# A change to a kernel

A Trainium2 kernel in raw Bass. Each change is traced through the code before it is run; then its result is given, and at the end why.

## The inputs

From the reference program:

~~~python
D_MODEL = 1024
BATCH = 1
SEQ = 256
DEPTH = 2
LRU_WIDTH = 512
LRU_BLOCKS = 8
LRU_BLOCK = LRU_WIDTH // LRU_BLOCKS
LRU_C = 8.0
CONV_WIDTH = 4
RWKV_HEADS = 8
RWKV_HEAD = 64
RWKV_WIDTH = RWKV_HEADS * RWKV_HEAD
W_LORA = 64
A_LORA = 64
G_LORA = 128
LN_X_EPS = 1e-5 * RWKV_HEAD
MLSTM_HEADS = 8
MLSTM_HEAD = 128
MLSTM_WIDTH = MLSTM_HEADS * MLSTM_HEAD
MLSTM_CHUNK = 128
D_FF = 2816
N_EXPERTS = 8
TOP_K = 2
EXPERT_BLOCK = 256
RMS_EPS = 1e-6
EVEN_IN = 2 * LRU_WIDTH + 3 * RWKV_WIDTH + W_LORA + A_LORA + G_LORA
ODD_IN = 2 * MLSTM_WIDTH + 2 * MLSTM_HEADS
kernel_name = 'hybrid_rglru_rwkv7_mlstm_moe'
~~~

The reference program's inputs, by name, type and shape:

~~~text
x: float32 [1, 256, 1024]
l0_norm_mix: float32 [1024]
l0_w_in: float32 [1024, 2816]
l0_conv_w: float32 [4, 512]
l0_conv_b: float32 [512]
l0_gate_a_w: float32 [8, 64, 64]
l0_gate_a_b: float32 [512]
l0_gate_x_w: float32 [8, 64, 64]
l0_gate_x_b: float32 [512]
l0_lru_lambda: float32 [512]
l0_shift_mu: float32 [1792]
l0_w0: float32 [512]
l0_w_up: float32 [64, 512]
l0_a0: float32 [512]
l0_a_up: float32 [64, 512]
l0_g_up: float32 [128, 512]
l0_k_k: float32 [512]
l0_k_a: float32 [512]
l0_r_k: float32 [8, 64]
l0_ln_x_w: float32 [512]
l0_ln_x_b: float32 [512]
l0_w_out: float32 [1024, 1024]
l0_norm_ffn: float32 [1024]
l0_ffn_w1: float32 [1024, 2816]
l0_ffn_w3: float32 [1024, 2816]
l0_ffn_w2: float32 [2816, 1024]
l1_norm_mix: float32 [1024]
l1_w_in: float32 [1024, 2064]
l1_conv_w: float32 [4, 1024]
l1_conv_b: float32 [1024]
l1_wq: float32 [8, 128, 128]
l1_wk: float32 [8, 128, 128]
l1_wv: float32 [8, 128, 128]
l1_ig_b: float32 [8]
l1_fg_b: float32 [8]
l1_mh_norm_w: float32 [1024]
l1_w_out: float32 [1024, 1024]
l1_norm_ffn: float32 [1024]
l1_router: float32 [1024, 8]
l1_moe_w1: float32 [8, 1024, 2816]
l1_moe_w3: float32 [8, 1024, 2816]
l1_moe_w2: float32 [8, 2816, 1024]
final_norm: float32 [1024]
~~~

## The kernel

This version passes the check below. Parts that the changes do not touch are left out, as marked.

~~~python
from contextlib import ExitStack
import numpy as np
import concourse.bass as bass
from concourse import mybir
ALU = mybir.AluOpType
ACT = mybir.ActivationFunctionType
AX = mybir.AxisListType
F32 = mybir.dt.float32
I32 = mybir.dt.int32
U32 = mybir.dt.uint32
U8 = mybir.dt.uint8
P = 128
T = 256
D = 1024
KD = D // P
CH = T // P
# ... lines 17 to 21 left out
NPROD = 7
P1, P6, P5, P7, P4, P2, P3 = range(1, NPROD + 1)
E = 8
HD = 64
# ... lines 26 to 29 left out
SLOTS = 96
# ... lines 31 to 34 left out
STAGES = 2 * E
UNITS = STAGES * KD
PAIRED = E * NB
USLOTS = 10
# ... lines 39 to 42 left out
SMALL = (1, 4, 7)
SMALL_CAP = 64
ORDER = [7] + [SMALL.index(p) if p in SMALL else len(SMALL) + [q for q in range(1, E) if q not in SMALL].index(p) for p in range(1, E)]
# ... lines 46 to 52 left out
    VECS[_name] = NV
    NV += _n
EPS, MEAN_D, ONES, BLK, IDENT, BLKM, SU, FLOOR, IOTA, ROWS = [2 * (i > 0) + P * (i - (i > 0)) for i in range(10)]
MASKS, LOW, EYE = ROWS + P, ROWS + 2 * P, ROWS + 2 * P + (LV - 1) * L
MEANS, PICK = EYE + L, EYE + L + 32
TOK, QUARTER, SIDE, EVEN, ODD, SPARE6, SPARE7 = [PICK + 32 + i for i in (0, 2, 3, 4, 5, 6, 7)]
# ... lines 59 to 65 stand in the diff
    c[:, IDENT:IDENT + P] = s == t
    c[:, BLK:BLK + P] = s // HD == t // HD
    c[:, ONES:ONES + P] = 1.0
    c[:, MEAN_D:MEAN_D + P] = 1.0 / D
    c[:, BLKM:BLKM + P] = (s // HD == t // HD) / HD
    c[:, SU:SU + P] = s < t
    c[:, FLOOR:FLOOR + P] = np.where(s <= t, 0.0, 1000.0)
    c[:, IOTA:IOTA + P] = t
# ... lines 74 to 77 left out
    c[:, SHORT:SHORT + E] = [32.0 * (p in SMALL) for p in range(E)]
    c[:, CAPS:CAPS + E] = [SMALL_CAP if p in SMALL else SLOTS for p in range(E)]
    c[:, MEANS + 8] = 1.0 / D
    c[:, PICK:PICK + 32] = s % 32 == np.arange(32)[None, :]
    p = np.arange(P)
    c[:, TOK], c[:, TOK + 1] = p + 1, p + 1 + P
    c[:, QUARTER], c[:, SIDE] = p // 32, p // 64
    c[:, EVEN], c[:, ODD] = (p // 32) % 2 == 0, (p // 32) % 2 == 1
    c[:, SPARE6] = 8 * T
    c[:, SPARE7] = 16 * T
    c[:, EPS] = 1e-6
    c[:, EPS + 1] = 1e-5 * HD
    s, t = s % L, np.arange(L)[None, :]
    c[:, MASKS:MASKS + L] = s < t
    c[:, MASKS + L:MASKS + 2 * L] = s <= t
# ... lines 93 to 100 left out
def hybrid_rglru_rwkv7_mlstm_moe(nc, A, out):
    ctx = ExitStack()
    with ctx:
        def sb(name, shape, dt=F32):
            return ctx.enter_context(nc.sbuf_tensor(name, shape, dt))
        def sem(name):
            return ctx.enter_context(nc.semaphore(name))
        REG = RS * D
        W = sb("W", [P, 3 * REG + D])
# ... lines 110 to 114 left out
        S = sb("S", [P, SLOT9 + 8 * QN])
        cf = sb("cf", [P, NCONST])
        lm = sb("lm", [P, 2 * L], U8)
        vec = sb("vec", [P, NV])
        misc = sb("misc", [P, 96])
        rs = W[:, RC + RS * D:RC + RS * D + T]
        ps = ctx.enter_context(nc.psum_tensor("ps", [P, 8, 512], F32))
        def view(buf, start, pattern, /, **dims):
            n = 1
            for v in dims.values():
                n *= v
            return buf[:, start:start + n].rearrange(pattern, **dims)
        def col(name, j):
            return vec[:, VECS[name] + j:VECS[name] + j + 1]
        def con(at, rows=slice(0, P), n=P):
            return cf[rows, at:at + n]
        WIN_BLOCKS = [(20, 2), (12, 2), (14, 2), (8, 4), (0, 4), (16, 4), (4, 4)]
        win = []
        at = RA
# ... lines 134 to 142 left out
        at = 0
# ... lines 144 to 216 left out
        at = 0
# ... lines 218 to 231 left out
        row = S[0:8, at0:at0 + 10 * T].rearrange("p (n t) -> p n t", n=10)
# ... lines 233 to 236 left out
        at = 0
# ... lines 238 to 243 left out
        SG = view(S, take(E * T), "p (e t) -> p e t", e=E, t=T)
        OH = view(S, take(CH * E * SLOTS), "p (c e s) -> p c e s", c=CH, e=E, s=SLOTS)
        xtok = xn[:, :, :].rearrange("p (c k) t -> p c (k t)", c=CH)
        xsc = x[:, :, :].rearrange("p (c k) t -> p c (k t)", c=CH)
        xback = view(S, SLOT9, "p (c n) -> p c n", c=CH, n=D)
        rowsel = S[:, at - CH * E * SLOTS:at - CH * E * SLOTS + E * SLOTS].rearrange("p (b s) -> p b s", s=32)
        xmv = SG[:, :, :].rearrange("p (c e) t -> p c (e t)", c=CH)
        landed, turned = SG[:, 0:3, :].rearrange("p e t -> p (e t)"), SG[:, 3:6, :].rearrange("p e t -> p (e t)")
        UN = 2 * 4 * QN
        assert at <= PAIR6 + 2 * D <= PAIR4
        slots = [W[:, UN * i:UN * (i + 1)] for i in range(9)] + [S[:, SLOT9:SLOT9 + UN]]
        w13 = [slot.rearrange("p (w q n) -> p w q n", w=2, q=4, n=QN) for slot in slots]
        xg_over = view(W, UN * OVER_SLOTS, "p (e k s) -> p e k s", e=E, k=KD, s=SLOTS)
# ... lines 257 to 260 left out
        ye = W[:, at1:at1 + D]
        rt = W[:, at1 + D:at1 + D + 128].rearrange("p (n e) -> p n e", n=16)
        wrt = view(W, at1 + D - KD * 32, "p (k e) -> p k e", k=KD, e=32)
        parts = dmat[:, 0, 0:T]
# ... lines 265 to 276 stand in the diff
        gidx = sb("gidx", [P, 24], U32)
        chosen_expert = sb("chosen_expert", [1, E], I32)
        srt = hidT[:, :, :, :].rearrange("p b t n -> p (b t n)")
        old4, new4 = [srt[:, i:i + 32].rearrange("p (a e) -> p a e", a=4) for i in (0, 32)]
        key, rank, place = [srt[:, i:i + 8] for i in (64, 72, 80)]
# ... lines 282 to 289 stand in the diff
        in_d = [sem(f"in_d{i}") for i in range(7)] + [in_x]
        in_win = in_d[0:7]
        in_wo0 = sem("in_wo0")
        in_u = [sem(f"in_u{i}") for i in range(9)] + [in_late]
        in_f13, in_f2 = in_u[0:3], in_u[3:7]
        U_BASE, D_BASE = [4, 4, 3, 1, 1, 1, 1, 0, 0, 3], 1
        in_xm, in_z, in_qkv, in_wo1, in_rt, in_wrt = sem("in_xm"), sem("in_z"), sem("in_qkv"), sem("in_wo1"), sem("in_rt"), sem("in_wrt")
        stored = sem("stored")
        in_x2, in_win2, in_small0 = in_xm, in_z, in_wo1
        in_m, IM0 = in_con, 32
        in_xr, XR0 = in_xm, 32
        dve_seq, act_seq, pool_seq = sem("dve_seq"), sem("act_seq"), sem("pool_seq")
        sq_done, mean_done, root_done, xn_done = sem("sq_done"), sem("mean_done"), sem("root_done"), sem("xn_done")
        zeroed, sum_done = sem("zeroed"), sem("sum_done")
        proj, part, mixed, lgact = sem("proj"), sem("part"), sem("mixed"), sem("lgact")
        omm_done, lora_act, kk_sq, kk_sum, kk_root, kk_ready = [sem(n) for n in
            ("omm_done", "lora_act", "kk_sq", "kk_sum", "kk_root", "kk_ready")]
        z_done, sg_done, am_done, a_done, g_done, g_out, cum_done, e_done = [sem(n) for n in
            ("z_done", "sg_done", "am_done", "a_done", "g_done", "g_out", "cum_done", "e_done")]
        lam_exp, sp4_done, lgelu = sem("lam_exp"), sem("sp4_done"), sem("lgelu")
        conv0, lgate, lgate_out, lth, lroot, y_lru = [sem(n) for n in
            ("conv0", "lgate", "lgate_out", "lth", "lroot", "y_lru")]
        ops_done, tr_done, tr_out, pair_done, pair_out, xt_init, m_raw, low_done, scaled = [sem(n) for n in
            ("ops_done", "tr_done", "tr_out", "pair_done", "pair_out", "xt_init", "m_raw", "low_done", "scaled")]
        bonus_out = sem("bonus_out")
        zmm, zcp, xmm, xcp = sem("zmm"), sem("zcp"), sem("xmm"), sem("xcp")
        nv_done, nv_out, u_done, u_out, st_done, st_out, y_done, y_out = [sem(n) for n in
            ("nv_done", "nv_out", "u_done", "u_out", "st_done", "st_out", "y_done", "y_out")]
        ln_mm, ln_c, ln_sq, ln_root, bonus_mm, y_rw = [sem(n) for n in
            ("ln_mm", "ln_c", "ln_sq", "ln_root", "bonus_mm", "y_rw")]
        wo_done, res_done = sem("wo_done"), sem("res_done")
# ... lines 321 to 323 left out
        up_done, silu_done, hid_done, prod = [sem(n) for n in ("up_done", "silu_done", "hid_done", "prod")]
        xw_done, raw_out, tw_done = sem("xw_done"), sem("raw_out"), sem("tw_done")
# ... lines 326 to 332 left out
        gt_done, p1, rows_in, row_m, rows_done, gtr_done, gtok_out = [sem(n) for n in
            ("gt_done", "p1", "rows_in", "row_m", "rows_done", "gtr_done", "gtok_out")]
        xm_out, z_out, conv1, xc_done, qkv_done, qk_out, kv_out = [sem(n) for n in
            ("xm_out", "z_out", "conv1", "xc_done", "qkv_done", "qk_out", "kv_out")]
        kq_done, dlog_done, exp_done, sT_done, nd_done, nd_out = [sem(n) for n in
            ("kq_done", "dlog_done", "exp_done", "sT_done", "nd_done", "nd_out")]
        rden_done, rms_done, yt_done, ytr_done, y1_done = [sem(n) for n in
            ("rden_done", "rms_done", "yt_done", "ytr_done", "y1_done")]
        wrt_done, parts_out, ms_out = sem("wrt_done"), sem("parts_out"), sem("ms_out")
        lg_done, tk_done, tk_out, rt_exp_in, rt_exp, sel_done, pos_done, count_out, slots_done, flag_done = [sem(n) for n in
            ("lg_done", "tk_done", "tk_out", "rt_exp_in", "rt_exp", "sel_done", "pos_done", "count_out", "slots_done", "flag_done")]
        count_done = sem("count_done")
# ... lines 345 to 351 stand in the diff
        in_wf, WF0 = in_wo0, 16
# ... lines 353 to 359 stand in the diff
            s = unit_slot(n, u)
            before = U_BASE[s]
            for m in range(n):
                before += len([v for v in range(UNITS) if unit_slot(m, v) == s])
            return 16 * (before + u // (OVER_SLOTS if n else USLOTS) + 1)
        def pair_slot(n, v):
            return v % (OVER_PAIRS if n else DSLOTS)
        def pair_in(n, v):
            s = pair_slot(n, v)
            before = D_BASE
            for m in range(n):
# ... lines 371 to 377 stand in the diff
            return 0 if n == 0 else 4 * n - 3
        def tiles(n, g):
            return (0, 2) if n == 0 and g // 2 in SMALL else (0, 1, 2)
        def hids(n, g):
            return sum(len(tiles(m, i)) for m in range(n) for i in range(STAGES)) + sum(len(tiles(n, i)) for i in range(g))
        def yts(n):
# ... lines 384 to 391 stand in the diff
            if g in (0, STAGES - 1):
                return ()
# ... lines 394 to 400 stand in the diff
        block = ctx.enter_context(nc.Block())
        TURNS = [("project", i) for i in range(10)] + [("gate", i) for i in range(4)] + [("project", 10)]
# ... lines 403 to 408 left out
        def half(i):
            return slice(HD * i, HD * i + HD)
        def prods(q, i):
            return NPROD * (q - 1) + i
# ... lines 413 to 416 left out
        def _(sp):
# ... lines 418 to 422 left out
            for b, (j0, n) in enumerate(WIN_BLOCKS):
                if b:
                    sp.dma_start(win[b], w[:, :, j0 * P:(j0 + n) * P]).then_inc(in_win[b], 16)
                if b == 1:
                    sp.dma_start(cf[:, ONES:], A["cf"][:, ONES:]).then_inc(in_late, 16)
# ... lines 428 to 439 left out
            for p in range(3, NPAIR):
                if p == 3:
                    sp.wait_ge(up_done, 2)
                else:
                    sp.wait_ge(prod, prods(p - 3, NPROD))
                load13(p)
            sp.wait_ge(prod, prods(8, NPROD))
            load2(1)
            sp.wait_ge(prod, prods(9, NPROD))
            load2(2)
# ... lines 450 to 456 stand in the diff
            sp.wait_ge(prod, prods(NPAIR + 2, NPROD))
            sp.dma_start(wqkv, A["wqkv"].rearrange("p (a h n) -> p a h n", a=3, h=8)).then_inc(in_qkv, 16)
            sp.wait_ge(prod, prods(NPAIR + 3, NPROD))
# ... lines 460 to 475 left out
            def load_u(n, u):
                p, i = divmod(u, 2 * KD)
                src = chosen_rows(u13, p, i, 2 * KD) if p else u13[u]
                sp.dma_start(w13[unit_slot(n, u)], src.rearrange("p (w q n) -> p w q n", w=2, q=4)).then_inc(in_u[unit_slot(n, u)], 16)
# ... lines 480 to 483 left out
            def refill_unit(n, u):
                ahead = OVER_SLOTS if n else USLOTS
                if u + ahead < UNITS:
                    sp.wait_ge(m_u, UNITS * n + u + 1)
# ... lines 488 to 496 left out
            def first_refills():
                for g in range(STAGES):
                    for k in range(KD):
                        refill_unit(0, g * KD + k)
                        if g * KD + k == KD + 2:
                            sp.wait_ge(ix_done, IX0 + 1)
# ... lines 503 to 508 left out
                sp.wait_ge(m_u, LAST + 1)
# ... lines 510 to 547 left out
            with sp.If(over != 0):
                sp.wait_ge(in_wf, WF0 + 16)
                for n in range(1, PASSES):
                    read_experts()
                    sp.wait_ge(m_u, UNITS * n)
                    for i in range(OVER_SLOTS):
                        load_u(n, i)
                    sp.wait_ge(m_d, NB * E * n)
                    for v in range(OVER_PAIRS):
# ... lines 557 to 563 stand in the diff
                sp.wait_ge(m_u, UNITS * PASSES)
                sp.dma_start(wrow, A["wf"].broadcast_to([P, D])).then_inc(in_wf, 16)
            for c, i in ((0, 0), (0, 1), (1, 0), (1, 1)):
                sp.wait_ge(xn_done, 3 * KD + 4 + 2 * c + i + 1)
                sp.dma_start(out[c * P:(c + 1) * P, 512 * i:512 * (i + 1)], xtok[:, c, 512 * i:512 * (i + 1)]).then_inc(stored, 16)
# ... lines 569 to 579 stand in the diff
            nc.gpsimd.tensor_copy(XX[:, :, :, :, :].rearrange("p q x j t -> p (q x j) t"),
                                  con(EYE, n=L).unsqueeze(1).broadcast_to([P, 32, L])).then_inc(xt_init, 1)
# ... lines 582 to 585 left out
                                        DSC.rearrange("p j c -> p (j c)").unsqueeze(2).broadcast_to([P, 4 * NC, L]), ALU.mult).then_inc(scaled, 1)
            pool.wait_ge(m_raw, 2)
# ... lines 588 to 600 stand in the diff
            def gather(e):
                if e > 1:
                    pool.wait_ge(xg_done, XG0 + e - 1)
                for b in tiles(0, 2 * e):
                    nc.gpsimd.indirect_dma_start(landed[:, T * b:T * (b + 1)], None, x_rows.rearrange("r (i n) -> (r i) n", i=4),
                                                 bass.IndirectOffsetOnAxis(ap=gidx[:, 3 * e + b:3 * e + b + 1], axis=0),
                                                 bounds_check=4 * (T + 1) - 1, oob_is_err=False).then_inc(g_in, 16)
# ... lines 608 to 631 stand in the diff
                return nc.tensor.matmul(o, l, r, start=start, stop=stop, **kw)
            def summed_mean(i, bank, squares):
# ... lines 634 to 636 left out
            def drained(turn):
                kind, i = TURNS[turn]
                if kind == "gate":
                    pe.wait_ge(lgate_out, i + 1)
                elif i in SHIFTED:
# ... lines 642 to 665 left out
            def pair(i):
                c2, kind = divmod(i, 3)
# ... lines 668 to 857 left out
            for i in range(2):
                pe.wait_ge(y_rw, i + 1)
# ... lines 860 to 868 left out
            def product(q, r, first, weights, moving):
# ... lines 870 to 874 left out
                ins.then_inc(prod, 1)
# ... lines 876 to 905 left out
            def down_pair(d):
# ... lines 907 to 916 left out
                ins.then_inc(prod, 1)
# ... lines 918 to 1075 left out
            def gather(n, i):
                e0, e1 = GATHERS[i]
                pe.wait_ge(oh_done, 2 * n + (1 if i == 0 else 2))
                if n:
                    pe.wait_ge(xs_done, XS0 + 2 * CH)
                o, w = (e1 - e0) * SLOTS, KD * n * len(GATHERS)
                for k in range(KD):
                    if i == 0:
                        bank, at = k // 2, (k % 2) * o
                    else:
                        bank, at = 6 + k % 2, 0
                        if k >= 2:
                            pe.wait_ge(m_xg, xgs(n) + 4 + 8 * (i - 1) + k - 1)
                        elif i == 2:
                            pe.wait_ge(m_xg, xgs(n) + 12)
                        else:
                            pe.wait_ge(sg_out, sgs(n) + 3 + k)
                    for c in range(CH):
                        rows = xsc[:, c, :].rearrange("p (m k) -> p k m", k=KD)[:, k, :] if i else xsc[:, c, k * P:(k + 1) * P]
                        ins = mm(ps[:, bank, at:at + o], rows,
                                 OH[:, c, e0:e1, :].rearrange("p e s -> p (e s)"), c == 0, c == 1)
                    if i or k % 2:
                        ins.then_inc(m_gather, 1)
# ... lines 1099 to 1104 left out
            def scatter_matrices(n):
# ... lines 1106 to 1111 left out
                for i in range(4):
                    if i >= 2:
                        pe.wait_ge(sg_out, sgs(n) + i - 1)
                    for u in range(2):
                        for c in range(CH):
# ... lines 1117 to 1122 stand in the diff
                        pe.wait_ge(m_yout, E)
                    for i in range(2):
                        h = half(i)
                        mm(ps[:, 2 * c + i, :], SG[h, E - 2, c * P:(c + 1) * P], ye[h, 0:512], True, True).then_inc(m_sc, 1)
                    return
                if e == E - 1:
                    pe.wait_ge(m_add, adds(n, e))
                elif c == 0:
                    pe.wait_ge(m_yout, yts(n) + e + 1)
                pe.wait_ge(m_hid, hids(n, min(2 * e + 3, STAGES - 1)) + 1 + c)
                for i in range(2):
                    if e == E - 1 and c == 0:
                        pe.wait_ge(m_yout, yts(n) + e + i + 1)
                        pe.wait_ge(y_half, YH0 + 2 * n + i - 1)
                    ins = mm(ps[:, 2 * c + i, :], SG[:, e, c * P:(c + 1) * P], ye[:, 512 * i:512 * (i + 1)], True, True)
                    if i or e == E - 1:
                        ins.then_inc(m_sc, 1)
            def up(n, g):
                e = g // 2
                if g >= 4 and g % 2 == 0 and n:
                    pe.wait_ge(m_add, adds(n, e - 1))
# ... lines 1144 to 1150 left out
                for k in range(KD):
                    u = g * KD + k
                    pe.wait_ge(in_u[unit_slot(n, u)], unit_in(n, u))
# ... lines 1154 to 1156 left out
                    for t in tiles(n, g):
                        if k == 0 and (n or g):
                            pe.wait_ge(m_hid, hids(*before) + (tiles(*before).index(t) + 1 if t in tiles(*before) else 0))
                        for w in range(2):
                            for q in range(4):
                                ins = mm(ps[32 * q:32 * q + 32, 2 * t + w, 0:QN], rows[:, k, 32 * t:32 * t + 32],
                                         w13[unit_slot(n, u)][:, w, q, :], k == 0, k == KD - 1)
# ... lines 1164 to 1169 stand in the diff
                if p == 0:
# ... lines 1171 to 1176 stand in the diff
                if p == 5:
                    pe.wait_ge(m_ht, hids(n, 2 * e + 2))
# ... lines 1179 to 1181 left out
                for turn in range(2 if n == 0 and e in SMALL else 3):
# ... lines 1183 to 1189 left out
                    for g in range(4):
                        i, odd = divmod(g, 2)
                        u, t = (odd, 1) if turn == 2 else (turn, 2 * odd)
                        h, b = divmod(2 * p + u, NB)
                        ins = mm(ps[32 * g:32 * g + 32, 6 + turn // 2, :], hidT[:, h, t, 32 * b:32 * b + 32],
                                 w2p[:, u, 512 * i:512 * (i + 1)], p == 0 and turn != 1, p == NB - 1 and turn != 0,
                                 skip_group_check=True)
# ... lines 1197 to 1235 left out
            with pe.If(over != 0):
                for n in range(1, PASSES):
                    pe.wait_ge(m_add, adds(n, 0))
                    experts(n)
        @block.scalar
        def _(act):
            n = [0]
            def step(ins):
                n[0] += 1
                ins.then_inc(act_seq, 1)
                act.wait_ge(act_seq, n[0])
            A_ = nc.scalar.activation
            act.dma_start(vec[:, :], A["vecs"]).then_inc(in_con, 16)
            act.dma_start(cf[:, 0:ONES], A["cf"][:, 0:ONES]).then_inc(in_con, 16)
# ... lines 1250 to 1274 left out
            A_(mix[0:HD, 12, :], mix[0:HD, 12, :], ACT.Tanh).then_inc(lora_act, 1)
# ... lines 1276 to 1348 left out
            for c in range(NC):
                c2, u = divmod(c, 2)
                act.wait_ge(nv_done, c + 1)
                A_(RHS[half(u), c2, 0].rearrange("p j v -> p (j v)"), ps[half(u), 0, c2 * T:(c2 + 1) * T], ACT.Copy).then_inc(nv_out, 1)
                act.wait_ge(u_done, 2 * c + 1)
                A_(U[half(u), c2, 0].rearrange("p j v -> p (j v)"), ps[half(u), 2, c2 * T:(c2 + 1) * T], ACT.Copy).then_inc(u_out, 1)
# ... lines 1355 to 1367 left out
            for p in range(1, NPAIR):
                act.wait_ge(prod, prods(p, P1))
                A_(u1, ps[:, region(p, 0), 0:T], ACT.Copy).then_inc(u1_out, 1)
                act.wait_ge(prod, prods(p, P2))
# ... lines 1372 to 1375 left out
            for d in range(ND):
                act.wait_ge(prod, prods(NPAIR + d, P1))
# ... lines 1378 to 1428 left out
            def tokens_out(i):
                for c in range(CH):
                    act.wait_ge(tk_done, 2 * i + c + 1)
                    A_(xtok[:, c, 512 * i:512 * (i + 1)], ps[:, 4 + 2 * i + c, :], ACT.Copy).then_inc(tk_out, 1)
# ... lines 1433 to 1459 left out
            def expert_out(n, e):
# ... lines 1461 to 1467 stand in the diff
                        A_(ye[:, 0:512], ps[:, 6, :], ACT.Copy)
                        A_(ye[:, 512:768], ps[:, 7, 0:T], ACT.Copy).then_inc(m_yout, 1)
                    return
                act.wait_ge(m_sc, adds(n, e))
                for i in range(2):
                    for b2 in range(1 if e == E - 1 else 2):
                        ins = A_(ye[64 * b2:64 * b2 + 64, 512 * i:512 * (i + 1)], ps[64 * i:64 * i + 64, 6 + b2, :], ACT.Copy)
                    if i or e == E - 1:
                        ins.then_inc(m_yout, 1)
# ... lines 1477 to 1502 left out
            with act.If(over != 0):
                for turn in range(1, PASSES):
                    expert_out(turn - 1, E - 1)
                    if turn == 1:
                        act.wait_ge(in_xr, XR0 + 32)
# ... lines 1508 to 1512 left out
                act.wait_ge(m_sc, adds(PASSES, 0))
            A_(misc[:, 86:87], con(EPS, n=1), ACT.Sqrt)
            expert_out(0, E - 1)
            for c, i in ((0, 0), (0, 1), (1, 0), (1, 1)):
                act.wait_ge(xn_done, 3 * KD + 2 * c + i + 1)
                A_(junk[:, 2 * c + i, :], xtok[:, c, 512 * i:512 * (i + 1)], ACT.Square, accum_out=fsum[:, 2 * c + i:2 * c + i + 1]).then_inc(sq_done, 1)
# ... lines 1519 to 1522 left out
        def _(dve):
            V = nc.vector
            n = {}
            def step(ins, s=dve_seq):
                n[s.name] = n.get(s.name, 0) + 1
                ins.then_inc(s, 1)
                dve.wait_ge(s, n[s.name])
# ... lines 1530 to 1580 left out
            V.tensor_scalar(misc[:, 24:28], SP4, -2.0, None, ALU.mult).then_inc(sp4_done, 1)
# ... lines 1582 to 1625 left out
            def pair(i):
                c2, kind = divmod(i, 3)
# ... lines 1628 to 1689 left out
            for c in range(NC):
                c2, u = divmod(c, 2)
                dve.wait_ge(nv_done, c + 1)
                V.tensor_copy(RHS[half(u), c2, 1].rearrange("p j v -> p (j v)"), ps[half(u), 1, c2 * T:(c2 + 1) * T]).then_inc(nv_out, 1)
# ... lines 1694 to 1696 left out
                V.tensor_copy(U[half(u), c2, 1].rearrange("p j v -> p (j v)"), ps[half(u), 3, c2 * T:(c2 + 1) * T]).then_inc(u_out, 1)
# ... lines 1698 to 1712 left out
            for i in range(2):
# ... lines 1714 to 1720 left out
                V.tensor_tensor(xn[:, 4 + 2 * i:6 + 2 * i, :], y1f[:, j0, :], gate_rw[:, j0, :], ALU.mult).then_inc(y_rw, 1)
# ... lines 1722 to 1789 left out
            for p in range(1, NPAIR):
# ... lines 1791 to 1794 left out
                dve.wait_ge(prod, prods(p, P6))
# ... lines 1796 to 1798 left out
                dve.wait_ge(prod, prods(p, P7))
# ... lines 1800 to 1805 left out
                dve.wait_ge(prod, prods(p, P4))
                V.tensor_tensor(both[2], pair_of(u3), pair_of(r[3]), ALU.add)
                dve.wait_ge(prod, prods(p, P3))
# ... lines 1809 to 1818 left out
            for d in range(ND):
# ... lines 1820 to 1827 left out
                dve.wait_ge(prod, prods(q, P6))
# ... lines 1829 to 1834 left out
                dve.wait_ge(prod, prods(q, P7))
# ... lines 1836 to 1842 left out
                dve.wait_ge(prod, prods(q, P4))
# ... lines 1844 to 1846 left out
                dve.wait_ge(prod, prods(q, P2))
                V.tensor_tensor(x11, x11, r[0], ALU.add).then_inc(res_done, 1)
                scaled_tile(2 * d)
                dve.wait_ge(prod, prods(q, P3))
# ... lines 1851 to 1948 left out
            iota8 = cf[:, IOTA:IOTA + 8]
# ... lines 1950 to 1968 left out
            def gather_matrices(es, scaled):
                for e in es:
                    for c in range(CH):
                        if scaled:
                            ins = V.tensor_scalar(OH[:, c, e, :], con(IOTA, n=SLOTS), rt[:, 14 + c, e:e + 1], rt[:, 6, 4 + c:5 + c], ALU.is_equal, ALU.mult)
                        else:
                            ins = V.tensor_scalar(OH[:, c, e, :], con(IOTA, n=SLOTS), rt[:, 14 + c, e:e + 1], None, ALU.is_equal)
                ins.then_inc(oh_done, 1)
# ... lines 1977 to 1983 stand in the diff
                    for c in range(CH):
                        ins = V.tensor_scalar(OHg[:, e, c, :], con(order), rt[:, 14 + c, e:e + 1], rt[:, 8 + c, e:e + 1], ALU.is_equal, ALU.mult)
# ... lines 1986 to 1990 left out
            V.tensor_copy(old4[:, 3, :], iota8)
            dve.wait_ge(count_done, 1)
            step(V.tensor_copy(old4[:, 2, :], ps[:, 4, 0:8]), count_out)
            step(V.scalar_tensor_tensor(key, old4[:, 2, :], float(E), con(FIRST_KEY, n=E), ALU.mult, ALU.add))
# ... lines 1995 to 2006 left out
            step(V.tensor_scalar(rt[:, 6, 3:4], rt[:, 6, 2:3], 0.0, None, ALU.is_gt))
            V.tensor_copy(flag[0:1, 0:1], rt[0:1, 6, 3:4]).then_inc(flag_done, 1)
            step(V.tensor_scalar(old4[:, 0:2, :], new4[:, 0:2, :], 31.5, None, ALU.is_gt))
            step(V.tensor_tensor(old4[:, 0:2, :], old4[:, 0:2, :], con(SHORT, n=E).unsqueeze(1).broadcast_to([P, CH, E]), ALU.mult))
            step(V.tensor_tensor(rt[:, 14:16, :], new4[:, 0:2, :], old4[:, 0:2, :], ALU.add))
            for c in range(CH):
                for k in range(2):
                    ins = V.tensor_scalar(chosen[:, c, k, :], iota8, rt[:, 4 + c, k:k + 1], None, ALU.is_equal)
# ... lines 2015 to 2026 stand in the diff
            step(V.tensor_scalar(rt[:, 7, 0:2], rt[:, 6, 0:2], 1.0, None, ALU.add))
            step(V.reciprocal(rt[:, 7, 0:2], rt[:, 7, 0:2]))
            step(V.tensor_tensor(rt[:, 7, 2:4], rt[:, 7, 0:2], rt[:, 6, 0:2], ALU.mult))
            for c in range(CH):
                V.tensor_scalar(rt[:, 8 + c, :], iota8, rt[:, 4 + c, 0:1], rt[:, 7, c:c + 1], ALU.is_equal, ALU.mult)
                ins = V.tensor_scalar(rt[:, 10 + c, :], iota8, rt[:, 4 + c, 1:2], rt[:, 7, 2 + c:3 + c], ALU.is_equal, ALU.mult)
# ... lines 2033 to 2038 left out
            def slots():
                dve.wait_ge(rr_done, RR0 + 1)
                V.tensor_tensor(rowsel[:, 0:16, :], ps[:, 6, :].rearrange("p (b s) -> p b s", s=32),
                                con(PICK, n=32).unsqueeze(1).broadcast_to([P, 16, 32]), ALU.mult)
# ... lines 2043 to 2071 stand in the diff
                                          vec[:, w0:w0 + KD].unsqueeze(2).broadcast_to([P, KD, 32]), ALU.mult)
                ins.then_inc(xg_done, 1)
            def add(n, e, c):
                dve.wait_ge(m_sc, adds(n, e) + c + 1)
                V.tensor_tensor(xtok[:, c, :], xtok[:, c, :], ps[:, 2 * c:2 * c + 2, :].rearrange("p b n -> p (b n)"), ALU.add).then_inc(m_add, 1)
            def add_half(first, c, i, done):
                dve.wait_ge(m_sc, first + 2 * c + i + 1)
                return V.tensor_tensor(xtok[:, c, 512 * i:512 * (i + 1)], xtok[:, c, 512 * i:512 * (i + 1)], ps[:, 2 * c + i, :], ALU.add).then_inc(done, 1)
            def last_out(n):
                dve.wait_ge(m_d, NB * E * (n + 1))
                for i in range(2):
                    V.tensor_copy(ye[64:128, 512 * i:512 * (i + 1)], ps[64 * i:64 * i + 64, 7, :]).then_inc(y_half, 1)
# ... lines 2084 to 2098 left out
            def experts(n):
                hidden(n, 0)
                if n == 0:
                    slots()
# ... lines 2103 to 2105 left out
                if n == 0:
# ... lines 2107 to 2125 stand in the diff
                for c, i in ((0, 0), (0, 1), (1, 0), (1, 1)):
                    add_half(adds(n, E - 1), c, i, m_add)
                dve.wait_ge(m_add, adds(n + 1, 0))
# ... lines 2129 to 2131 left out
            with dve.If(over != 0):
                dve.wait_ge(xs_done, XS0 + CH)
                for turn in range(1, PASSES):
                    added(turn - 1)
                    V.tensor_scalar(rt[:, 14:16, :], rt[:, 14:16, :], -float(SLOTS), None, ALU.add).then_inc(pos_shifted, 1)
# ... lines 2137 to 2141 left out
                dve.wait_ge(m_sc, adds(PASSES, 0))
                dve.wait_ge(in_wf, WF0 + 32)
            def scaled(c, i):
                o = slice(512 * i, 512 * (i + 1))
                V.scalar_tensor_tensor(xtok[:, c, o], xtok[:, c, o], frec[:, c:c + 1], wrow[:, o], ALU.mult, ALU.mult).then_inc(xn_done, 1)
# ... lines 2147 to 2170 left out
    for name, at in VECS.items():
# ... lines 2172 to 2220 left out
~~~

## The check

Each version is built for the chip and then run in the instruction-level simulator with its race detector on. The run must end, and the outputs must be finite and agree with the reference within bounds. A version can fail by a data race, a semaphore race, a deadlock, NaN or inf, wrong values, a read of memory that it has not written, or a refusal by the build. The simulator fills memory that was never written with NaN and refuses most reads of bytes that still belong to an earlier tile.

## Change 1, to the kernel above

~~~diff
--- before.py
+++ after.py
@@ -59,7 +59,6 @@
 RANKS, FIRST_KEY, SHORT, CAPS = [PICK + 40 + E * i for i in range(4)]
 ROWS_LAST = PICK + 40 + 4 * E
 NCONST = ROWS_LAST + P
-YROWS = 2 * T + 1
 def constants():
     s, t = np.arange(P)[:, None], np.arange(P)[None, :]
     c = np.zeros((P, NCONST), np.float32)
@@ -265,12 +264,12 @@
         assert at1 + D + 128 <= 3 * REG + D
         LAST = UNITS - KD
         wrow = slots[LAST % USLOTS][:, 0:D]
-        yback = [slots[(LAST - 2 + a) % USLOTS][:, D * c:D * (c + 1)] for a in range(2) for c in range(CH)]
+        slot_sel = view(cf, MASKS, "p (s t) -> p s t", s=2, t=T)
+        token_of = (rt[:, 0:2, :], rt[:, 12:14, :])
         fsum, ftot, frec = misc[:, 88:92], misc[:, 92:94], misc[:, 94:96]
         junk = hidT[:, :, :, :].rearrange("p b t n -> p (b t n)")[:, 0:2048].rearrange("p (c n) -> p c n", c=4)
         vrow, tok4 = misc[:, 0:24], misc[:, 24:48]
-        v6, t6, t7 = misc[:, 48:56], misc[:, 56:64], misc[:, 64:72]
-        zero = S[:, 11584:11584 + D]
+        v6 = misc[:, 48:56]
         gb = sb("gb", [8, 2])
         idx = sb("idx", [P, CH, 8], U32)
         flag = sb("flag", [1, 1], I32)
@@ -282,8 +281,6 @@
         less, perm = [srt[:, i:i + 64].rearrange("p (a e) -> p a e", a=8) for i in (96, 160)]
         moved = srt[:, 256:512].rearrange("p (a b e) -> p a b e", a=4, b=8)
         chosen = srt[:, 512:544].rearrange("p (c k e) -> p c k e", c=CH, k=2)
-        sidx = idx
-        y_rows = nc.dram_tensor("y_rows", (YROWS, D), F32, kind="Internal").ap()
         m_rows = nc.dram_tensor("m_rows", (8, T), F32, kind="Internal").ap()
         x_rows = nc.dram_tensor("x_rows", (T + 1, D), F32, kind="Internal").ap()
         in_x, in_con, in_late = sem("in_x"), sem("in_con"), sem("in_late")
@@ -345,7 +342,7 @@
         oh_done, ohg_done, sgt_done, sg_out = [sem(n) for n in ("oh_done", "ohg_done", "sgt_done", "sg_out")]
         m_u, m_silu, m_hid, m_ht, m_d, m_yout, m_sc, m_add, m_gather, m_xg = [sem(n) for n in
             ("m_u", "m_silu", "m_hid", "m_ht", "m_d", "m_yout", "m_sc", "m_add", "m_gather", "m_xg")]
-        pool_io, g_in, y_sent = sem("pool_io"), sem("g_in"), sem("y_sent")
+        pool_io, g_in, sel_made = sem("pool_io"), sem("g_in"), sem("sel_made")
         pos_shifted, PS0 = flag_done, 1
         xs_done, XS0 = lam_exp, 1
         y_half, YH0 = xt_init, 1
@@ -353,7 +350,7 @@
         rr_done, RR0 = z_done, 1
         ix_done, IX0 = sp4_done, 1
         xg_done, XG0 = omm_done, 3
-        ADDS = 4
+        ADDS = 4 * E
         def unit_slot(n, u):
             return u % (OVER_SLOTS if n else USLOTS)
         def unit_in(n, u):
@@ -371,7 +368,7 @@
                 before += len([i for i in range(PAIRED) if pair_slot(m, i) == s])
             return 16 * (before + v // (OVER_PAIRS if n else DSLOTS) + 1)
         def adds(n, e):
-            return 0 if n == 0 else ADDS + (2 * E + 2) * (n - 1) + 2 * e
+            return 4 * e if n == 0 else ADDS + (2 * E + 2) * (n - 1) + 2 * e
         def xgs(n):
             return 0 if n == 0 else 20 * n - 16
         def sgs(n):
@@ -384,8 +381,6 @@
             return 0 if n == 0 else (E + 1) * n - 1
         def gins(e):
             return sum(16 * len(tiles(0, 2 * i)) for i in range(1, e + 1))
-        def sents(e):
-            return sum(16 if i in SMALL else 32 for i in range(e))
         SQ = {"mix0": 0, "ffn0": 1, "mix1": 2, "ffn1": 3, "final": 4}
         def pairs_behind(g, k):
             e, turns = (g - 1) // 2, {}
@@ -394,7 +389,7 @@
             if g == 1:
                 turns = {3: (0,), 5: (1,), 6: (2,), 7: (3, 4)}
             elif g % 2:
-                turns = {1: (0,), 3: (1,), 5: (2,), 7: (3, 4)}
+                turns = {2: (0,), 4: (1,), 5: (2,), 7: (3, 4)}
             else:
                 turns = {1: (5,), 2: (6,), 4: (7,), 5: (8,), 7: (9, 10)}
             return [(e, p) for p in turns.get(k, ())]
@@ -450,7 +445,6 @@
             w = A["l1_w_in"].rearrange("(k p) n -> p k n", p=P)
             sp.wait_ge(prod, prods(NPAIR, NPROD))
             sp.dma_start(wxm, w[:, :, 0:D]).then_inc(in_xm, 16)
-            sp.wait_ge(pool_io, 16 * 5)
             sp.dma_start(wgt, A["wgt"].rearrange("p (k n) -> p k n", k=KD)).then_inc(in_rt, 16)
             sp.wait_ge(prod, prods(NPAIR + 1, NPROD))
             load2(3)
@@ -557,7 +551,7 @@
                         load_d(n, v)
                     if n == 1:
                         sp.wait_ge(m_add, adds(1, 0))
-                        sp.wait_ge(pool_io, 16 * 11)
+                        sp.wait_ge(pool_io, 16 * CH)
                         for c in range(CH):
                             sp.dma_start(xback[:, c, :], x_rows[1 + P * c:1 + P * (c + 1), :]).then_inc(in_xr, 16)
                     refills(n)
@@ -569,11 +563,6 @@
             sp.wait_ge(stored, 16 * 4)
         @block.gpsimd
         def _(pool):
-            n = [0]
-            def step(ins):
-                n[0] += 1
-                ins.then_inc(pool_seq, 1)
-                pool.wait_ge(pool_seq, n[0])
             nc.gpsimd.memset(lxp[:, :, 0:3], 0.0).then_inc(zeroed, 1)
             pool.wait_ge(in_late, 48)
             pool.wait_ge(proj, 1)
@@ -588,13 +577,6 @@
             for lv in range(2, LV):
                 nc.gpsimd.tensor_tensor(ML[:, lv - 1].rearrange("p q j t -> p (q j) t"), M[:, :, :, :].rearrange("p q j t -> p (q j) t"),
                                         con(LOW + (lv - 1) * L, n=L).unsqueeze(1).broadcast_to([P, 16, L]), ALU.mult).then_inc(low_done, 1)
-            pool.wait_ge(y_rw, 2)
-            pool.wait_ge(prod, prods(2, NPROD))
-            step(nc.gpsimd.memset(zero, 0.0))
-            pool.dma_start(x_rows[0:1, :], zero[0:1, :]).then_inc(pool_io, 16)
-            for i in range(2 * CH):
-                pool.dma_start(y_rows[1 + P * i:1 + P * (i + 1), :], zero).then_inc(pool_io, 16)
-            pool.wait_ge(pool_io, 16 * 5)
             pool.wait_ge(res_done, 16)
             nc.gpsimd.memset(xmp[:, :, 0:3], 0.0).then_inc(zeroed, 1)
             nc.gpsimd.memset(vx[:, :, :, P:P + 1], 1.0).then_inc(zeroed, 1)
@@ -608,24 +590,9 @@
             pool.wait_ge(xs_done, XS0 + CH)
             for c in range(CH):
                 pool.dma_start(x_rows[1 + P * c:1 + P * (c + 1), :], xmv[:, c, :]).then_inc(pool_io, 16)
-            pool.wait_ge(pool_io, 16 * 7)
             pool.wait_ge(ix_done, IX0 + 1)
-            for e in range(1, 3):
+            for e in range(1, E):
                 gather(e)
-            for e in range(E - 1):
-                pool.wait_ge(m_yout, e + 1)
-                nc.gpsimd.indirect_dma_start(y_rows.rearrange("r (h n) -> (r h) n", h=2), bass.IndirectOffsetOnAxis(ap=sidx[:, 0, e:e + 1], axis=0),
-                                             ye[:, 0:512], None, bounds_check=2 * YROWS - 1, oob_is_err=False).then_inc(y_sent, 16)
-                if e not in SMALL:
-                    nc.gpsimd.indirect_dma_start(y_rows.rearrange("r (h n) -> (r h) n", h=4), bass.IndirectOffsetOnAxis(ap=sidx[:, 1, e:e + 1], axis=0),
-                                                 ye[:, 512:768], None, bounds_check=4 * YROWS - 1, oob_is_err=False).then_inc(y_sent, 16)
-                if e + 3 < E:
-                    gather(e + 3)
-            pool.wait_ge(y_sent, sents(E - 1))
-            pool.wait_ge(in_u[unit_slot(0, UNITS - 1)], unit_in(0, UNITS - 1))
-            for a in range(2):
-                for c in range(CH):
-                    pool.dma_start(yback[2 * a + c], y_rows[1 + T * a + P * c:1 + T * a + P * (c + 1), :]).then_inc(pool_io, 16)
         @block.tensor
         def _(pe):
             def mm(o, l, r, start, stop, **kw):
@@ -1117,6 +1084,24 @@
                             ins = nc.tensor.transpose(ps[:, 6 + i % 2, u * T + c * P:u * T + (c + 1) * P], OHg[:, 2 * i + u, c, :], con(IDENT))
                     ins.then_inc(sgt_done, 1)
             def scatter(n, e, c):
+                if n == 0 and e < E - 1:
+                    if c == 0:
+                        pe.wait_ge(m_yout, e + 1)
+                        pe.wait_ge(sel_made, e + 1)
+                    else:
+                        pe.wait_ge(m_add, adds(0, e) + 2)
+                    t = slice(c * P, (c + 1) * P)
+                    for i in range(2):
+                        ins = mm(ps[:, 6 + i, :], slot_sel[half(i), 0, t], ye[half(i), 0:512], True, e in SMALL, skip_group_check=True)
+                        if e in SMALL:
+                            ins.then_inc(m_sc, 1)
+                    for odd in range(2) if e not in SMALL else ():
+                        for i in range(2):
+                            g = slice(HD * i + 32 * odd, HD * i + 32 * odd + 32)
+                            ins = mm(ps[:, 6 + i, T * odd:T * odd + T], slot_sel[g, 1, t], ye[g, 512:768], False, odd == 1, skip_group_check=True)
+                            if odd:
+                                ins.then_inc(m_sc, 1)
+                    return
                 if n == 0:
                     if c == 0:
                         pe.wait_ge(m_hid, hids(0, STAGES))
@@ -1164,6 +1149,8 @@
                     ins.then_inc(m_u, 1)
                     if n == 0 and g == 0 and k < 2:
                         gather_first(k + 2)
+                    if n == 0 and g % 2 and g >= 3 and k < CH:
+                        scatter(0, (g - 3) // 2, k)
                     for e2, p in pairs_behind(g, k) if n == 0 else ():
                         down(0, e2, p)
             def down(n, e, p):
@@ -1171,6 +1158,8 @@
                     pe.wait_ge(m_ht, hids(n, 2 * e + 1))
                     if n or e:
                         pe.wait_ge(m_yout, yts(n) + e)
+                    if n == 0 and e:
+                        pe.wait_ge(m_add, adds(0, e))
                     if n == 0 and e == 0:
                         pe.wait_ge(ix_done, IX0 + 1)
                         pe.wait_ge(sg_out, 1)
@@ -1461,7 +1450,7 @@
                 act.wait_ge(m_d, NB * (E * n + e + 1))
                 if n == 0:
                     if e:
-                        act.wait_ge(y_sent, sents(e))
+                        act.wait_ge(m_sc, adds(0, e))
                     if e in SMALL:
                         A_(ye[:, 0:512], ps[:, 6, :], ACT.Copy).then_inc(m_yout, 1)
                     else:
@@ -1977,7 +1966,7 @@
             def row_matrices(es):
                 for e in es:
                     for c in range(CH):
-                        ins = V.tensor_scalar(OH[:, c, e, :], con(IOTA, n=SLOTS), rt[:, 14 + c, e:e + 1], rt[:, c, e:e + 1], ALU.is_equal, ALU.mult)
+                        ins = V.tensor_scalar(OH[:, c, e, :], con(IOTA, n=SLOTS), rt[:, 14 + c, e:e + 1], con(TOK + c, n=1), ALU.is_equal, ALU.mult)
                 return ins
             def scatter_rows(es, order):
                 for e in es:
@@ -2015,12 +2004,6 @@
             step(ins)
             step(V.tensor_tensor(chosen, chosen, place.unsqueeze(1).unsqueeze(1).broadcast_to([P, CH, 2, E]), ALU.mult))
             step(V.reduce_sum(rt[:, 4:6, 0:2], chosen, AX.X))
-            for c in range(CH):
-                ins = V.tensor_scalar(rt[:, c, :], iota8, rt[:, 4 + c, 1:2], float(T), ALU.is_equal, ALU.mult)
-            step(ins)
-            for c in range(CH):
-                ins = V.tensor_scalar(rt[:, c, :], rt[:, c, :], con(TOK + c, n=1), None, ALU.add)
-            step(ins)
             step(V.tensor_tensor(rt[:, 6, 0:2], rt[:, 2:4, 1], rt[:, 2:4, 0], ALU.subtract))
             step(V.tensor_tensor(rt[:, 6, 0:2], rt[:, 6, 0:2], rt[:, 6, 4:6], ALU.mult), rt_exp_in)
             dve.wait_ge(rt_exp, 1)
@@ -2043,29 +2026,35 @@
                 step(V.tensor_tensor(rowsel[:, 16:24, :], ps[:, 7, 0:T].rearrange("p (b s) -> p b s", s=32),
                                      con(PICK, n=32).unsqueeze(1).broadcast_to([P, 8, 32]), ALU.mult))
                 step(V.reduce_sum(vrow, rowsel, AX.X))
-                step(V.tensor_scalar(tok4, vrow, T + 0.5, -float(T), ALU.is_gt, ALU.mult))
-                step(V.tensor_tensor(tok4, tok4, vrow, ALU.add))
                 vr = vrow.rearrange("p (e b) -> p e b", b=3)
                 step(V.tensor_scalar(v6, vr[:, :, 0], con(EVEN, n=1), None, ALU.mult))
                 step(V.scalar_tensor_tensor(v6, vr[:, :, 2], con(ODD, n=1), v6, ALU.mult, ALU.add))
-                V.tensor_scalar(t6, v6, 0.0, con(SPARE6, n=1), ALU.is_equal, ALU.mult)
-                step(V.tensor_scalar(t7, vr[:, :, 1], 0.0, con(SPARE7, n=1), ALU.is_equal, ALU.mult))
-                V.scalar_tensor_tensor(t6, v6, 2.0, t6, ALU.mult, ALU.add)
-                step(V.scalar_tensor_tensor(t7, vr[:, :, 1], 4.0, t7, ALU.mult, ALU.add))
-                V.tensor_scalar(sidx[:, 0, :], t6, con(SIDE, n=1), None, ALU.add)
-                V.tensor_scalar(sidx[:, 1, :], t7, con(QUARTER, n=1), None, ALU.add)
+                for c in range(CH):
+                    V.tensor_scalar(token_of[0][:, c, :], v6, -1.0 - P * c, None, ALU.add)
+                    V.tensor_scalar(token_of[1][:, c, :], vr[:, :, 1], -1.0 - P * c, None, ALU.add)
+                step(V.tensor_scalar(tok4, vrow, 0.0, 8.0 * T, ALU.is_equal, ALU.mult))
+                step(V.tensor_scalar(vrow, vrow, 4.0, con(QUARTER, n=1), ALU.mult, ALU.add))
+                V.tensor_tensor(gidx[:, :], tok4, vrow, ALU.add)
                 dve.wait_ge(sgt_done, 1)
-                dve.wait_ge(pool_io, 16 * 7)
+                dve.wait_ge(pool_io, 16 * CH)
                 V.tensor_copy(SG[:, E - 2, :], ps[:, 7, T:2 * T]).then_inc(sg_out, 1)
-                step(V.tensor_scalar(vrow[:, 0:21], tok4[:, 0:21], 0.0, 8.0 * T, ALU.is_equal, ALU.mult))
-                step(V.tensor_scalar(tok4, tok4, 4.0, con(QUARTER, n=1), ALU.mult, ALU.add))
-                V.tensor_copy(gidx[:, 21:24], tok4[:, 21:24])
-                V.tensor_tensor(gidx[:, 0:21], tok4[:, 0:21], vrow[:, 0:21], ALU.add).then_inc(ix_done, 1)
+                V.memset(landed, 0.0).then_inc(ix_done, 1)
+            def slots_of(e):
+                for a in range(1 if e in SMALL else 2):
+                    for c in range(CH):
+                        ins = V.tensor_scalar(slot_sel[:, a, c * P:(c + 1) * P], con(IOTA), token_of[a][:, c, e:e + 1], None, ALU.is_equal)
+                ins.then_inc(sel_made, 1)
+            def scattered(e, c):
+                for i in range(2):
+                    o = slice(512 * i, 512 * (i + 1))
+                    dve.wait_ge(m_sc, adds(0, e) + 2 * c + i + 1)
+                    V.scalar_tensor_tensor(xtok[:, c, o], ps[:, 6 + i, :], rt[:, 8 + c, e:e + 1], xtok[:, c, o], ALU.mult, ALU.add).then_inc(m_add, 1)
             def gathered(e):
                 dve.wait_ge(g_in, gins(e))
                 for b in tiles(0, 2 * e):
                     ins = V.transpose(turned[:, T * b:T * (b + 1)], landed[:, T * b:T * (b + 1)])
                 step(ins)
+                V.memset(landed, 0.0)
                 w0 = VECS["moe_norm"]
                 for b in tiles(0, 2 * e):
                     ins = V.tensor_tensor(xg[:, (e + 1) % 2, :, 32 * b:32 * b + 32], turned[:, T * b:T * (b + 1)].rearrange("p (k s) -> p k s", k=KD),
@@ -2107,19 +2096,17 @@
                     gathered(2)
                 for e in range(E):
                     if e < E - 1:
+                        if n == 0:
+                            slots_of(e)
                         hidden(n, 2 * e + 2)
+                        for c in range(CH) if n == 0 else ():
+                            scattered(e, c)
                         hidden(n, 2 * e + 3)
                         if n == 0 and e + 3 < E:
                             gathered(e + 3)
                         if n:
                             for c in range(CH):
                                 add(n, e, c)
-                    elif n == 0:
-                        dve.wait_ge(pool_io, 16 * 11)
-                        for a in range(2):
-                            for c in range(CH):
-                                ins = V.scalar_tensor_tensor(xtok[:, c, :], yback[2 * a + c], rt[:, 7, 2 * a + c:2 * a + c + 1], xtok[:, c, :], ALU.mult, ALU.add)
-                            step(ins)
                 if n:
                     last_out(n)
             def added(n):
~~~

### Trace

1. Hunks in order.
- YROWS is removed. `yback`, `zero`, `t6`, `t7` go; `slot_sel` (cf columns from MASKS, 512 wide) and `token_of` (rt rows 0:2 and 12:14) arrive.
- `sidx` and `y_rows` go.
- `y_sent` becomes `sel_made`; ADDS goes from 4 to 4*E = 32; `adds(0,e)` is 4e; `sents` goes; odd-stage `pairs_behind` starts at k=2.
- SP: the 16*5 wait before `wgt` goes, and 16*11 becomes 16*CH.
- Pool: zero fills, y_rows scatters and yback loads go; gathers run for e=1..7.
- PE: new `scatter` branch for n=0 in banks 6,7, called from `up`, and an `m_add` wait in `down`.
- ACT: waits `m_sc` instead of `y_sent`.
- DVE: `row_matrices` scalar changed, rt row 0:2 arithmetic removed, `slots` rewritten, `slots_of`, `scattered` and a memset in `gathered` added, final yback sum removed.

2. Does `slot_sel` cover live constants? MASKS = 2+9*128 = 1154, and its end is 1666. LOW is 1282. T=256 with `c2, u = divmod(c, 2)` over NC chunks suggests L=64, and LV=6 would give EYE=1602 and MEANS=1666, an exact end. LV and L are in left-out lines. The overwritten columns are the RWKV masks and EYE, whose printed readers are layer-0 Pool operations. PICK, TOK and QUARTER lie above MEANS, so with these values they stay intact.

3. Does rt hold anything live in the reused rows? The only printed reader of `rt[:, c, e]` was `row_matrices`, now `con(TOK + c, n=1)`, holding token+1. The printed lines show no reader of 12:14; lines 2033 to 2038 are left out. Weights sit in 8 and 9, positions in 14 and 15.

4. Decode of the selectors. `v6` holds token+1 for slot tile 0 on even quarters and tile 2 on odd ones; `vr[:, :, 1]` holds tile 1 for every quarter. Token 130 gives 131; with c=1, 131-1-128 = 2, and `con(IOTA)` matches column 2. An empty slot gives -1 or -129 and matches nothing. `token_of` reads vrow before `step(V.tensor_scalar(tok4, ...))`, and vrow is overwritten only after that step has waited. v6 was stepped too.

5. Gather indices without a zero row. An empty slot gives 8*256 + quarter = 2048..2051, above 4*257-1 = 1027, so it is skipped. Row 0 of x_rows is then never read by the gather; `xback` starts at row 1. A skipped row leaves `landed` as it was, so is it zero? `V.memset(landed, 0.0).then_inc(ix_done, 1)` precedes gather(1). In `gathered`, the transpose is stepped, the memset follows, and the later `xg_done` increment comes from a Vector instruction behind it; that queue is strict FIFO. gather(2) waits XG0+1 = 4, reached after gathered(1). gather(7) waits XG0+6, reached after gathered(6).

6. Is x_rows written before gather(1)? The Pool wait on pool_io is gone. DVE waits 16*CH = 32 before the memset that gives ix_done, and both Pool DMAs make exactly 32. The same wait ends the reads of SG through `xmv` before `landed` and SG[:,6] are overwritten. SP also waits 32. The removed 16*5 wait before `wgt` guarded the zero buffer, whose memset is gone as well.

7. Layout of the new products. `down` puts tiles 0 and 2 at partition 64i+32odd, output half i, in bank 6. The product `slot_sel[half(i), 0, t]` by `ye[half(i), 0:512]` sums both tiles into bank 6+i. Tile 1 lies in ye[:,512:768] with quarter q = 2i+odd, as the old h=4 index showed; slice g is that quarter and lands at columns T*odd of bank 6+i. The first product starts the whole bank on all partitions, so the start=False ones accumulate. Operands begin at 0, 32, 64 or 96, which are legal row positions. ye[:,512:768] is read only for e not in SMALL, where ACT wrote it.

8. Could row tiles collide? The Trainium skill's PSUM page warns that different row tiles may not write one bank together. For bank 6 the sequence is rows 0-63, then 0-31, then 32-63, with bank 7 products between. The last pair uses disjoint rows of the array and one bank without a semaphore. On silicon this is a hazard if they overlap. The intervening bank 7 product separates them in issue, but that is no stated guarantee. It remains the riskiest point; TensorE instructions start and complete in program order.

9. Semaphore counts. SMALL experts increment m_sc once for each i, two per c; the others increment only for odd=1, also two per c. Expert 0 runs 1..4; expert 3 runs 13..16; expert 6 ends at 28. `scattered` waits adds+2c+i+1 and adds four to m_add. In the overflow branch `add_half(28, ...)` waits m_sc up to 32 and brings m_add to 32 = ADDS. Overflow formulas start at 32.

10. Bank reuse. scatter(0,0) comes at g=3, k=0 and 1, after down(0,10) at g=2, k=7, and waits m_yout 1. down(1,0) at g=3, k=2 waits m_add 4. For c=1 the wait is m_add 2, after DVE has read both banks. For the last, g=15: scatter(0,6) at k=0,1, then down(7,0) waits 28. ACT overwrites ye for e after m_sc 4e, so PE has finished reading it.

11. Selector reuse. slots_of(1) is behind scattered(0,1), which waited m_sc 4, so PE is done with the old selector. PE waits sel_made e+1 before reading.

12. Can the order lock? At g=3, k=0 PE already waits m_hid for stage 2, so hidden(2) is over and scattered(0,0) is next on DVE. It needs only m_sc. hidden(3) follows it and needs all of up(3), which PE reaches once c=1 passes. expert_out(0) was already required by down(1,0) within stage 3, before silu of stage 3 could run. gather(3) needs gathered(2), placed before the loop.

13. Operands of `scattered`: one PSUM input, a [P,1] scalar and xtok in SBUF, legal. rt[:,8+c,e] is the same weight used by `scatter_rows`; overflow tokens match no slot and keep to later passes.

14. Weighing: values, counts and orders close. The riskiest new access is the scatter into banks 6 and 7, closed by the m_yout, m_add and m_sc waits; leftover doubt concerns row-tile writes, rt[12:14] and the mask columns. The expected outcome is a pass.

Verdict before the run: it passes the check (chance of passing: 77 in 100).

### Result

The version failed with a data race.

~~~text
PsumBankConflict: PSUM bank conflict (core 0): PE WRITE(ps) and the earlier PE WRITE(ps) both use PSUM bank 6, partitions 0-31, and nothing orders them: the earlier instruction is PE instruction #2896 and engine PE is only synchronized with PE instructions through #2877. PSUM collision: two Tensor Engine matmuls from different row tiles (stationary operands at SBUF partitions 0 and 32, tiling mode 32x128) write the same PSUM bank quadrant (partitions 0-127 and 0-127) without ordering. The PE array runs different row tiles of one tiling mode concurrently; on trn2 this is NRT error 1004 (PSUM_COLLISION) at 4 or more fp32 columns per matmul and silently wrong sums at 1-2 columns.
Prior Instruction I-8480 :  PE Matmult out=[dt.float32@ps_set+3072:[[4096, 128], [1, 256]]] in=[dt.float32@W_set+34048:[[34816, 32], [1, 256]], dt.float32@cf_set+1410:[[1898, 32], [1, 128]]] start_tensor_calc=False stop_tensor_calc=False tile_size=(32, 128) tile_position=(0, 0) 
Current Instruction I-8482 :  PE Matmult out=[dt.float32@ps_set+3328:[[4096, 128], [1, 256]]] in=[dt.float32@W_set+1148160:[[34816, 32], [1, 256]], dt.float32@cf_set+62146:[[1898, 32], [1, 128]]] start_tensor_calc=False stop_tensor_calc=True tile_size=(32, 128) tile_position=(32, 0)  update:S[m_sc]++1
~~~

## Trying a fix

Step 8 found it. I-8480 is the `odd == 0` product, tile_position (0, 0), and I-8482 the `odd == 1` product, (32, 0), both in bank 6. PE is synchronized only through #2877, before #2896. Bank 7 has the same pair at rows 64 and 96. Each needs a completion wait.

~~~diff
--- before.py
+++ after.py
@@ -1096,10 +1096,12 @@
                         if e in SMALL:
                             ins.then_inc(m_sc, 1)
+                    wide = len([b for b in range(e) if b not in SMALL])
                     for odd in range(2) if e not in SMALL else ():
+                        if odd:
+                            pe.wait_ge(pool_seq, 2 * (CH * wide + c + 1))
                         for i in range(2):
                             g = slice(HD * i + 32 * odd, HD * i + 32 * odd + 32)
                             ins = mm(ps[:, 6 + i, T * odd:T * odd + T], slot_sel[g, 1, t], ye[g, 512:768], False, odd == 1, skip_group_check=True)
-                            if odd:
-                                ins.then_inc(m_sc, 1)
+                            ins.then_inc(m_sc if odd else pool_seq, 1)
                     return
                 if n == 0:
~~~

Both even-quarter products now increment `pool_seq`, which the change left without a printed user, and PE waits for both before the odd ones. Experts 0, 2, 3, 5 and 6 give four increments each, so the waits run 2, 4, up to 20. `m_sc` keeps its counts. A left-out use of `pool_seq`, or a fault in the mask columns or rt rows that the conflict hid, remains the main risk; a pass is somewhat more likely than not. Chance of passing: 72 in 100.

The patched version passed the check.

The pass confirms that the wait on `pool_seq` closes the conflict, and the feared second fault did not show; the patched version was not run on a chip. It cures the fault and gives up the overlap of even and odd quarters. One wait per `c` serves both banks; with one row tile per bank no such wait would be needed.

## Why change 1 failed

The rule is in the message and on the Trainium skill's PSUM page: different row tiles of one tiling mode must not write one bank and quadrant unordered. Disjoint columns do not help, and a chip would be harmed too. Before the change these lines had no such products: expert rows of the first pass, except the last expert's, went through `y_rows` by DMA and were added on Vector.

The trace in hindsight. Step 8 found the place and listed the row tiles correctly, then let it go with "TensorE instructions start and complete in program order". That order does not protect two row tiles: the Trainium skill's TensorE page has packed tiles starting about 4 ns apart, and its PSUM page demands synchronisation there. The "disjoint rows of the array" were treated as a doubt, though together with the shared bank and the missing wait they make up the hazard.

Step 14 then called the access closed by "the m_yout, m_add and m_sc waits". Those lines stand before the group or after it; none stands inside `for odd in range(2)`, which is where the patched version waits.

The last expert's scatter in the passing kernel, `ps[:, 2 * c + i, :]` with `half(i)`, gives each bank one row tile. The 32-row pairs in one bank were new.

Step 2's end point is confirmed: a cf row of 1898 puts MEANS at 1666, so LV·L is 384, though LV and L singly stay unprinted. Steps 9 and 10 hold: the repair left the `m_sc` and `m_add` counts as they were.

To carry over. When a change adds matmuls whose operands span fewer than 128 partitions, list start partition and PSUM bank for each; two row tiles of one tiling mode in one bank and quadrant need a wait or an explicit drain between them, whatever their columns or issue order.
